# A change to a kernel

A Trainium2 kernel in raw Bass. Each change is traced through the code before it is run; then its result is given, and at the end why.

## The inputs

From the reference program:

~~~python
D_MODEL = 1024
BATCH = 1
SEQ = 1024
DEPTH = 1
HEAD_DIM = 64
D_MIX = D_MODEL
D_ATTN = D_MIX // 2
D_SGU = D_MIX - D_ATTN
N_ATTN_HEADS = D_ATTN // HEAD_DIM
N_SGU_GROUPS = D_SGU // HEAD_DIM
SGU_GROUP_DIM = D_SGU // N_SGU_GROUPS
D_IN_PROJ = 3 * D_ATTN + 2 * D_SGU
DILATED_BRANCHES = ((128, 1), (512, 4), (2048, 16))
SGU_CHUNK = 128
D_FF = 4 * D_MODEL
N_REL_BUCKETS = 32
REL_MAX_DISTANCE = 1024
RMS_EPS = 1e-6
LN_EPS = 1e-5
NEG_INF = -1e30
N_HEADS = 8
N_KV_HEADS = 2
ATTN_WIDTH = N_HEADS * HEAD_DIM
CONV_CH = D_MODEL - ATTN_WIDTH
N_IDX_HEADS = 8
IDX_DIM = 64
TOPK_MAX = 256
CONV_K = 31
D_FF_2 = 4 * D_MODEL
ROPE_THETA = 500000.0
Q_BLOCK = 128
EPS = 1e-6
SPLITS = (ATTN_WIDTH, N_KV_HEADS * HEAD_DIM, N_KV_HEADS * HEAD_DIM,
          N_IDX_HEADS * IDX_DIM, IDX_DIM, N_IDX_HEADS, 2 * CONV_CH)
D_IN = ATTN_WIDTH + 4 * N_KV_HEADS * HEAD_DIM // 2 + N_IDX_HEADS * IDX_DIM + IDX_DIM + N_IDX_HEADS + 2 * CONV_CH
_drawn_inputs = setup_inputs
def setup_inputs(seed=0):
    out = dict(first_inputs(seed))
    for name, value in second_inputs(seed + 1).items():
        if name != "x":
            out[name + "_2"] = value
    return out
def setup_inputs(seed=0):
    import zlib
    import numpy as np
    out = dict(_drawn_inputs(seed))
    spreads = {}
    factors = {'sgu_ln_b': 5.699,
     'b_ada_2': 6.038,
     'g_mix_2': 8.0,
     'conv_b_2': 56.694,
     'conv_norm_g_2': 44.689,
     'conv_norm_b_2': 64.0,
     'g_mlp_2': 8.0,
     'g_final_2': 8.408}
    for name, (base, spread) in spreads.items():
        noise = np.random.default_rng([zlib.crc32(name.encode()), seed]).standard_normal(out[name].shape)
        drawn = base * np.exp(spread * noise) if base else spread * noise
        out[name] = __import__('jax').numpy.asarray(drawn.astype(out[name].dtype))
    for name, factor in factors.items():
        out[name] = (out[name] * factor).astype(out[name].dtype)
    return out
~~~

## The kernel

This version passes the check below. Parts that the changes do not touch are left out, as marked.

~~~python
from contextlib import ExitStack
import numpy as np
import concourse.bass as bass
from concourse import mybir
F32 = mybir.dt.float32
F32R = mybir.dt.float32r
U32 = mybir.dt.uint32
U8 = mybir.dt.uint8
I32 = mybir.dt.int32
ACT = mybir.ActivationFunctionType
ALU = mybir.AluOpType
AX = mybir.AxisListType
P = 128
S = 1024
D = 1024
KT_N = D // P
# ... lines 17 to 40 left out
OUT1 = IN1 + N_IN1
FFN1 = OUT1 + 8
# ... lines 43 to 68 left out
A_XT = A_WLO + 8192
A_XH = A_XT + 32768
A_XL = A_XH + 32768
A_R = A_XL + 32768
N_STRIP = 512
N_TABLE = 2 * S + 2 * N_STRIP
N_SCORE = sum(P * (i + 1) for i in range(TOPK_TILE, NT))
def score_at(i):
    return sum(P * (j + 1) for j in range(TOPK_TILE, i))
# ... lines 78 to 142 left out
    def __init__(self, sem, n=0):
        self.sem, self.n = sem, n
# ... lines 145 to 151 left out
def build(nc, slabs, ada, xT, vecs, lnrow, sgu_wT, rel_bias, positions, consts, hot, outT, dbg=None):
# ... lines 153 to 155 left out
    def sem(name):
        return ctx.enter_context(nc.semaphore(name))
# ... lines 158 to 162 left out
    def small(name, n, dt=F32):
        t = at(name, [P, n], small_at[0], dt)
        small_at[0] += -(-4 * n // 32) * 32
        assert small_at[0] <= A_RAW
# ... lines 167 to 193 left out
    assert A_V + 8 * NT * ATT + 2 * S <= nc.sbuf_usable_end
# ... lines 195 to 211 left out
    ADA = [at(f"ADA{b}", [P, KT_N, P], A_R + 65536 + 4096 * b) for b in range(4)]
    RED = at("RED", [P, 12, P], A_XT + 15872)
# ... lines 214 to 221 left out
    assert A_R + 79872 + 4096 <= nc.sbuf_usable_end and A_WHI + 14336 + 2048 <= A_XT
# ... lines 223 to 243 left out
    assert o <= nc.sbuf_usable_end
# ... lines 245 to 251 left out
    assert A_COS + 12288 + 2 * 4224 <= nc.sbuf_usable_end
# ... lines 253 to 276 left out
    assert o <= A_XH
# ... lines 278 to 297 left out
    silc = small("silc", 8)
# ... lines 299 to 304 left out
    keep = small("keep", NQ, U32)
    mag = small("mag", NQ, U32)
    cand = small("cand", NQ, U32)
    thr = small("thr", NQ)
    above_mag = small("above_mag", NQ)
    eye = small("eye", CB)
    phase_b = small("phase_b", 4 * PHASES)
    raw_loaded = [sem(f"raw_loaded{b}") for b in range(2)]
    hi_ready, lo_ready = sem("hi_ready"), sem("lo_ready")
    slab_done = sem("slab_done")
    psum_free = [sem(f"psum_free{b}") for b in range(2)]
    params_loaded, sgu_loaded = sem("params_loaded"), sem("sgu_loaded")
    tile_loaded = [sem(f"tile_loaded{k}") for k in range(KT_N)]
    hot_loaded, tab_made, tab_stored = sem("hot_loaded"), sem("tab_made"), sem("tab_stored")
    tab_copied = sem("tab_copied")
    bias_loaded = [sem(f"bias_loaded{b}") for b in range(2)]
    x_hi, x_split = sem("x_hi"), sem("x_split")
    turned_in, turned, turn_out = sem("turned_in"), sem("turned"), sem("turn_out")
    sq_ready, sq_used = sem("sq_ready"), sem("sq_used")
    stat_ready, var_ready, root_ready = sem("stat_ready"), sem("var_ready"), sem("root_ready")
    rstd_ready, spread_ready, hf_ready = sem("rstd_ready"), sem("spread_ready"), sem("hf_ready")
    strip_loaded = [sem(f"strip_loaded{b}") for b in range(2)]
    row_loaded = [sem(f"row_loaded{b}") for b in range(2)]
    keys_rounded, queries_rounded, query_pad = sem("keys_rounded"), sem("queries_rounded"), sem("query_pad")
    operands_ready, ones_set = sem("operands_ready"), sem("ones_set")
    zeros_set, lows_ready = sem("zeros_set"), sem("lows_ready")
    values_ready = sem("values_ready")
    guard_scores, guard_taken = sem("guard_scores"), sem("guard_taken")
    row_ready, row_made = sem("row_ready"), sem("row_made")
    st_ready, st_taken, pt_ready, pt_used = sem("st_ready"), sem("st_taken"), sem("pt_ready"), sem("pt_used")
    sums_out = sem("sums_out")
    inverse_ready, att_scaled = sem("inverse_ready"), sem("att_scaled")
    least_scores, least_taken, shift_ready = sem("least_scores"), sem("least_taken"), sem("shift_ready")
    s2_ready, p2_ready, p2_used = sem("s2_ready"), sem("p2_ready"), sem("p2_used")
    sums2_out, inverse2_ready, att2_scaled = sem("sums2_out"), sem("inverse2_ready"), sem("att2_scaled")
    consts_ready, ones2_set = sem("consts_ready"), sem("ones2_set")
    eye_ready, wt_zero, wt_ready, wt_moved = sem("eye_ready"), sem("wt_zero"), sem("wt_ready"), sem("wt_moved")
    phases_ready, band_ready, conv_used, conv_out = sem("phases_ready"), sem("band_ready"), sem("conv_used"), sem("conv_out")
    conv_evicted = sem("conv_evicted")
    masks_made = sem("masks_made")
    first_scaled = sem("first_scaled")
    odd_ready, odd_used, even_ready, even_used = sem("odd_ready"), sem("odd_used"), sem("even_ready"), sem("even_used")
    stack_hi, stack_lo = sem("stack_hi"), sem("stack_lo")
    mixed_ready, mixed_mm, gated = sem("mixed_ready"), sem("mixed_mm"), sem("gated")
    dve_seq, act_seq, pool_seq = sem("dve_seq"), sem("act_seq"), sem("pool_seq")
    xre_loaded = [sem(f"xre_loaded{b}") for b in range(4)]
    xt_ready = sem("xt_ready")
    spilled, x_back = sem("spilled"), sem("x_back")
# ... lines 353 to 359 stand in the diff
    raw_copied = sem("raw_copied")
    ki_doubled, wi_turned, wi_ready = sem("ki_doubled"), sem("wi_turned"), sem("wi_ready")
    idx_scores, idx_relu, idx_added, idx_masked = sem("idx_scores"), sem("idx_relu"), sem("idx_added"), sem("idx_masked")
    v2_turned, v2_ready = sem("v2_turned"), sem("v2_ready")
    cu_raw, sig_ready, glu_ready = sem("cu_raw"), sem("sig_ready"), sem("glu_ready")
    conv_ready, conv_mean, conv_centred = sem("conv_ready"), sem("conv_mean"), sem("conv_centred")
    cand_ready, act_counted = sem("cand_ready"), sem("act_counted")
    unit_done, unit_hi, unit_lo, sums_made = sem("unit_done"), sem("unit_hi"), sem("unit_lo"), sem("sums_made")
    relued, squared, op_hi, op_lo, op_made = sem("relued"), sem("squared"), sem("op_hi"), sem("op_lo"), sem("op_made")
    bank_read, early_loaded = sem("bank_read"), sem("early_loaded")
    cleared, out_stored, mask01 = sem("cleared"), sem("out_stored"), sem("mask01")
    def V(name, k=0):
        c = VCOL[name] + k
        return vec[:, c:c + 1]
    flat = lambda t: t[:, :, :].rearrange("p a b -> p (a b)")
    Gf, TPf = [flat(t) for t in G], [flat(t) for t in TP]
    UNITS2 = [(i, r) for i in range(NT) for r in ((0, 1) if i < NT - 1 else (1, 0))]
    STEPS = [(u, c) for u, (i, r) in enumerate(UNITS2) for c in range(i + 1)]
    last_step = [max(n for n, (v, _) in enumerate(STEPS) if v == u) for u in range(len(UNITS2))]
    MIN_AHEAD = 2
    def least_by(n):
        u, c = STEPS[n]
        ahead, length = u + MIN_AHEAD, UNITS2[u][0] + 1
        return min(4 * ahead + 4 * (c + 1) // length, 4 * len(UNITS2))
    def mask_of(i):
        return MASKS[:, score_at(i):score_at(i + 1)]
    def diagonal(u):
        return (DGM if u < len(UNITS2) - 2 else DGM_LAST)[u % 2]
    def least_out(p):
        i = UNITS2[p // 4][0]
        return TPf[0][:, (p % 2) * HALF:(p % 2) * HALF + (i + 1) * P] if i < 4 else TPf[0][:, 0:(i + 1) * P]
    PE_TILES = 3
    PE_GROUPS = PHASES * PE_TILES
    FIRST_STEP, CONV_STEPS = 3, 54
    PHASES_OF_TILE, OUT_OF_TILE = 16 * PHASES * PHASES, 16 * PHASES * PHASES
    def band_of(n):
        return BAND[n % 3] if n < PHASES else BAND[3 + n % 2]
    def conv_by(n):
        total = BLOCKS * (PE_GROUPS - PHASES)
        return min(max(total * (n + 1 - FIRST_STEP) // CONV_STEPS, 0), total)
    def conv_end(n):
        return FIRST_STEP + CONV_STEPS * (n + 1 - PHASES) / (PE_GROUPS - PHASES)
    dve_taps = [(j, tap) for j in range(PE_TILES, 4) for tap in range(CONV_K)]
    TAPS_OF_UNIT = [0, 0, 0, 1, 1, 2, 1, 2, 2, 3, 2, 4, 4, 5, 4, 0] if dve_taps else [0] * 16
    assert sum(TAPS_OF_UNIT) == len(dve_taps)
    ACT_TILES, DVE_TILES = (1, 2, 5), (0, 3, 4)
    bits_beside = {m: 2 if m <= 10 and m != 5 else 3 for m in range(4, 17)}
    bits_beside[16] = BITS - sum(v for m, v in bits_beside.items() if m < 16)
    def halves(h):
        a, b = slice(0, DH), slice(DH, P)
        return (b, a) if h % 2 else (a, b)
    GUARD_AHEAD = 12
    GUARD_EARLY = 10
    PV_BEHIND = 3
    OPERAND_AT = (0, 1, 3, 4)
    ROUND_AT = 6
    def near_window(t):
        return min(max(P * t - DH, 0), S - 2 * P)
    def near_keys(back, t):
        return back[:, S - P * (t + 1):S - P * t]
    def far_keys(back, tile):
        c, a = divmod(tile, 2)
        first = S - 1 - c - 4 * (P * a + P - 1)
        return back[:, first:first + 4 * P - 3:4]
    by_class = lambda t: t.rearrange("p (u c) -> p c u", c=4)
    def near_queries(q, t):
        u0 = near_window(t) // 4
        return q.rearrange("p (c u) -> p c u", c=4)[:, :, u0:u0 + DH]
    def guard_out(p):
        return G[p % 2] if p < GUARD_EARLY else TP[0]
    def strip(h, d):
        s_ = STRIP[h % 2][:, 0, :] if d < 4 else STRIP[h % 2][:, 1, :]
        if d < 4:
            offs = [near_window(t) - P * t + P for t in (2 * d, 2 * d + 1)]
            dims = [[offs[1] - offs[0], 2], [1, 4], [4, DH]]
        else:
            offs = [P, 0]
            dims = [[-P, 2], [1, 2 * P]]
        return bass.AP(tensor=s_.tensor, offset=s_.offset + offs[0], ap=[list(s_.ap[0])] + dims)
    def taken(g):
        return psum_free[g % 2], g // 2 + 2
    def slabs_of(eng, g0, first, last, body):
        pairs = (last - first) // 2
        if pairs >= 2:
            with eng.Fori(0, pairs) as t:
                for j in range(2):
                    g = g0 + first + j
                    body(t * 2 + (first + j), t * 2 + g, g % 2, t + g // 2)
            first += 2 * pairs
        for m in range(first, last):
# ... lines 450 to 455 stand in the diff
    SQUARES_FROM, STAT_AT, MEANS_AT = len(STEPS) - 8, len(STEPS) - 3, FIRST_STEP + CONV_STEPS + 5
    SPREAD_AT = STAT_AT + 2
    LAST2 = len(UNITS2) - 1
    assert [u for u in range(len(UNITS2)) if last_step[u] + PV_BEHIND >= len(STEPS)] == [LAST2]
    def slab_of(unit):
        return FFN2 + FF_SLAB_AT[unit[:2]]
    def early(unit):
        return unit[0] == PAIR and unit[1] >= LAST_PART + 2 and unit[2] == 0
    def unit_source(unit):
        kind, n, v = unit
        if early(unit):
            return EARLY_RAW[:, n % 2, :]
        block = raw[slab_of(unit) % 2][:, :].rearrange("p (a n) -> p a n", n=UNIT_COLS)
        if kind == UP:
            return block[:, v, :]
        return WSUM[n % 2][:, SUM_OF[v], :] if v in SUM_OF else block[:, RAW_OF[v], :]
    def freed_by(r):
        return UNIT_AT[RING_UNITS[r - RING]] + 1
    PREPARE_AT = {}
    for r in range(FIRST_PREPARED, len(RING_UNITS)):
        step = max(freed_by(k) - 1 for k in range(RING, r + 1)) if r >= RING else -1
        PREPARE_AT.setdefault(step, []).append(r)
    def bank_of(pair, q):
        if q in (3, 5):
            return G[(FFN2 + UP_SLABS - 1) % 2][:, 1, :] if pair == PAIRS - 1 else TP[1][:, 1, :]
        if q == 2:
            return TP[1][:, 0, :]
        return G[(FFN2 + UP_SLABS - 2) % 2][:, pair % 2, :] if pair >= LAST_PART + 2 else TP[0][:, pair % 2, :]
    def tile_done(n):
        return UNIT_AT[(UP, n, 3)]
    def tile_step(n):
        return UNIT_AT[(UP, n + 1, 1)] if n % FF_TILES == 0 and n else tile_done(n)
    TILES_AT = {}
    for n in range(UP_SLABS):
        for stage in range(3):
            TILES_AT.setdefault(tile_step(n) + (stage if n < UP_SLABS - 1 else min(stage, 1)), []).append((n, stage))
    halves_of = lambda t: t.rearrange("p (a n) -> p a n", a=2)
    SQUARED_TILE = [t for p in range(FF_TILES) for t in (p + 4, p)]
    block = ctx.enter_context(nc.Block())
    @block.sync
    def _(sp):
        def load(g, b):
            sp.dma_start(raw[b][:, :], slabs[bass.ds(g, 1), :, :].rearrange("a p n -> p (a n)")
                         if not isinstance(g, int) else slabs[g, :, :]).then_inc(raw_loaded[b], 16)
        for k in range(KT_N):
            sp.dma_start(XT[:, k, :], xT_v[:, k, :]).then_inc(tile_loaded[k], 16)
        sp.dma_start(cst[:, :], consts).then_inc(params_loaded, 16)
        load(0, 0)
        sp.dma_start(vec[:, :], vecs).then_inc(params_loaded, 16)
        load(1, 1)
        first_loop, last_loop = (IN2 + 16 - 2) // 2, (OUT2 + 3 - 1) // 2
        assert IN2 % 2 == 0 and OUT2 % 2 == 1
        def next_slab(g):
            sp.wait_ge(lo_ready, g - 1)
            load(g, g % 2)
        def load_pairs(first, end):
            with sp.Fori(first, end) as t:
                for j in range(2):
                    sp.wait_ge(lo_ready, t * 2 + (1 + j))
                    load(t * 2 + (2 + j), j)
        def to_phases(j):
            sp.wait_ge(glu_ready, j + 1)
            sp.wait_ge(pool_seq, 3)
            sp.wait_ge(roped, 10)
            if j > 1:
                sp.wait_ge(conv_out, OUT_OF_TILE * (j - 1))
            for q in range(PHASES):
                for g in range(PHASES):
                    sp.dma_start(XP[j % 2][CB * q:CB * (q + 1), g, :], CUQ[CB * g:CB * (g + 1), j, q, :]).then_inc(phases_ready, 16)
        def to_channels(j, g):
            sp.wait_ge(conv_evicted, PHASES * j + g + 1)
            if j == 0:
                sp.wait_ge(conv_used, PHASES)
                sp.wait_ge(wt_moved, 1)
            for at_p in range(PHASES):
                p = PHASES - 1 - at_p
                sp.dma_start(YC[CB * g:CB * (g + 1), j, p * S // PHASES:(p + 1) * S // PHASES],
# ... lines 533 to 555 stand in the diff
        sp.wait_ge(guard_scores, NT * HEADS)
        next_slab(OUT1 + 1)
        load_pairs(OUT1 // 2, first_loop)
        next_slab(IN2 + 16)
        to_phases(0)
        next_slab(IN2 + 17)
        next_slab(IN2 + 18)
        to_phases(1)
        next_slab(OUT2)
        next_slab(OUT2 + 1)
        for j in range(PE_TILES):
            for g in range(PHASES):
                to_channels(j, g)
            if j + 2 < PE_TILES:
                to_phases(j + 2)
        next_slab(OUT2 + 2)
        load_pairs(last_loop, (FFN2 - 3) // 2 + 1)
        EARLY_AT = len(FF_SLABS) - 16
        for s in range(1, len(FF_SLABS)):
            kind, n = FF_SLABS[s]
            b = (FFN2 + s) % 2
            part, at_n = divmod(n, FF_TILES)
            first = FFN2 + 16 * (part // 2)
            if s < 4:
                sp.wait_ge(lo_ready, FFN2 + s - 1)
            else:
                sp.wait_ge(unit_lo, LAST_OF_SLAB[s - 2] + 1 - FIRST_PREPARED)
            if s == EARLY_AT:
                for e in range(2):
                    sp.dma_start(EARLY_RAW[:, e, :], slabs[FFN2 + 16 * GROUPS - 6 + e, :, HALF:HALF + UNIT_COLS]).then_inc(early_loaded, 16)
            if kind == UP:
                load(first + FF_TILES * (part % 2) + UP_ORDER[at_n], b)
            else:
                cols = slice(HALF * (part % 2), HALF * (part % 2 + 1))
                sp.dma_start(raw[b][:, :].rearrange("p (a n) -> p a n", a=2),
                             slabs[first + 8 + at_n:first + 8 + at_n + 5:4, :, cols].rearrange("a p n -> p a n")).then_inc(raw_loaded[b], 16)
        sp.wait_ge(out_stored, 16 * KT_N)
    @block.gpsimd
    def _(pool):
        pseq = Tally(pool_seq)
        pool.dma_start(HOT[0:33, :], hot).then_inc(hot_loaded, 16)
        pool.wait_ge(cleared, 1)
        pool.dma_start(RB[0:32, :], rel_bias).then_inc(hot_loaded, 16)
        pool.wait_ge(tab_copied, 1)
        pool.dma_start(tab_spill.rearrange("(h n) -> h n", h=HEADS), TAB[0:HEADS, :]).then_inc(tab_stored, 16)
        pool.wait_ge(tab_stored, 16)
        pool.wait_ge(x_split, KT_N)
        def load_bias(h):
            src = bass.AP(tensor=tab_spill.tensor, offset=h * N_TABLE + S - 896 - (P - 1),
                          ap=[[1, P], [1, 1920]])
            pool.dma_start(BIAS[h % 2][:, :], src).then_inc(bias_loaded[h % 2], 16)
        def load_strips(h):
            src = bass.AP(tensor=tab_spill.tensor, offset=h * N_TABLE + 2 * S, ap=[[1, P], [N_STRIP, 2], [1, 384]])
            pool.dma_start(STRIP[h % 2][:, :, :], src).then_inc(strip_loaded[h % 2], 16)
        pool.dma_start(SGW[:, :, :], sgu_wT.rearrange("p (g t) -> p g t", g=SGU_G)).then_inc(sgu_loaded, 16)
# ... lines 611 to 632 stand in the diff
        load_strips(0)
        load_strips(1)
        pool.wait_ge(lo_ready, OUT1)
        for b in range(2):
            other = halves(b)[1]
            one = ones[other, :].unsqueeze(1).broadcast_to([DH, NT, P])
            pool.tensor_tensor(QR[b][other, :].rearrange("p (t c) -> p t c", c=P), one, one, ALU.subtract).then_inc(query_pad, 1)
        pool.wait_ge(turned, 16)
        pool.wait_ge(slab_done, 1 + OUT1)
        for b in range(2):
            other = halves(b)[1]
            one = ones[other, :].unsqueeze(1).broadcast_to([DH, NT, P])
            for t in (KLO, QHR):
                pool.tensor_tensor(t[b][other, :].rearrange("p (t c) -> p t c", c=P), one, one, ALU.subtract).then_inc(zeros_set, 1)
        pool.wait_ge(zeros_set, 4)
        for b in range(2):
            row = halves(b)[1].start
            one = ones[row:row + 1, :].unsqueeze(1).broadcast_to([1, NT, P])
            pool.tensor_tensor(KLO[b][row:row + 1, :].rearrange("p (t c) -> p t c", c=P), one, one, ALU.mult).then_inc(ones_set, 1)
        def low_parts(h):
            own, other = halves(h)
            pool.wait_ge(ones_set, 4 if h else 2)
            if h:
                pool.wait_ge(values_ready, max(h, 2))
            if h > 2:
                pool.wait_ge(att_scaled, h - 2)
            in_class = lambda t: t.rearrange("p (c u) -> p c u", c=4)
            pool.wait_ge(operands_ready, 4 * h + 1)
            pool.tensor_tensor(in_class(QHL[h % 2][other, :]), by_class(QT[own, h // 2, :]),
                               in_class(QHL[h % 2][own, :].bitcast(F32)), ALU.subtract).then_inc(lows_ready, 1)
            pool.wait_ge(operands_ready, 4 * h + 2)
            pool.wait_ge(lows_ready, 2 * h + 1)
            pool.tensor_tensor(KLO[h % 2][own, ::-1], KT[own, h // 2, :], KH[h % 2][own, ::-1].bitcast(F32),
                               ALU.subtract).then_inc(lows_ready, 1)
            pool.wait_ge(lows_ready, 2 * h + 2)
        def scale_head(h):
            own = halves(h)[0]
            pool.wait_ge(inverse_ready, h + 1)
            pool.wait_ge(values_ready, min(h + 3, HEADS))
            if h:
                pool.wait_ge(att_scaled, h)
            pool.tensor_tensor(ATTN[h // 2][own, :], OL[h % 2][own, :], ATTN[h // 2][own, :], ALU.mult).then_inc(att_scaled, 1)
        def head_values(h):
            if h >= 2:
                pool.wait_ge(pt_used, NT * (h - 1))
            if h >= 3:
                pool.wait_ge(att_scaled, h - 2)
            pool.tensor_copy(VONE[h % 2][:, :, h % 2 * DH:(h % 2 + 1) * DH],
                             VV[:, :, h * DH:(h + 1) * DH]).then_inc(values_ready, 1)
# ... lines 682 to 722 left out
        pool.dma_start(POSI[:, :], positions.broadcast_to([P, S])).then_inc(pos_loaded, 16)
# ... lines 724 to 788 left out
        def weight_sums(pair):
# ... lines 790 to 795 left out
            pool.tensor_tensor(out[:, 0:2, :], quarter[:, 2, :].unsqueeze(1).broadcast_to([P, 2, UNIT_COLS]), quarter[:, 0:4:3, :],
# ... lines 797 to 808 left out
    def _(act):
# ... lines 810 to 852 left out
        act.activation(silc[:, :], vec[:, VCOL["c"]:VCOL["c"] + 8], ACT.Silu).then_inc(silc_ready, 1)
# ... lines 854 to 882 left out
        def round_queries(h):
# ... lines 884 to 886 left out
            else:
                act.wait_ge(lo_ready, OUT1)
# ... lines 889 to 941 left out
        def dilated_attention():
# ... lines 943 to 947 left out
            for n in range(NT * HEADS):
# ... lines 949 to 955 left out
                if n == NT * (HEADS - 1) + 1:
                    act.wait_ge(st_ready, NT * (HEADS - 1))
                    hi(OUT1, OUT1 % 2, OUT1 // 2)
# ... lines 959 to 969 left out
            hi(OUT1 + 1, (OUT1 + 1) % 2, (OUT1 + 1) // 2)
# ... lines 971 to 980 left out
        act.wait_ge(slab_done, 1 + OUT1)
# ... lines 982 to 996 left out
        out_squares(OUT1, ACC)
# ... lines 998 to 1012 left out
        def ffn(g0, which):
            def group(grp, last=False):
# ... lines 1015 to 1040 left out
            group(0)
            with act.Fori(1, GROUPS - 1) as grp:
                group(grp)
            group(GROUPS - 1, last=True)
# ... lines 1045 to 1061 left out
        act.wait_ge(mod_ready, 1)
# ... lines 1063 to 1088 left out
        def count_signs(bits):
            for _ in range(bits):
# ... lines 1091 to 1111 left out
        for m in range(5, N_IN2):
# ... lines 1113 to 1120 left out
            count_signs(bits_beside.get(m, 0))
# ... lines 1122 to 1261 left out
        for r in PREPARE_AT.get(-1, ()):
            unit_high(r)
        for at_u, (kind, n, v) in enumerate(FF_UNITS):
            for r in PREPARE_AT.get(at_u, ()):
# ... lines 1266 to 1268 left out
            for tile, stage in TILES_AT.get(at_u, ()):
# ... lines 1270 to 1277 left out
    def _(pe):
# ... lines 1279 to 1312 left out
        def fill(n, g):
            pe.wait_ge(lo_ready, g + 1)
            pe.wait_ge(psum_free[g % 2], g // 2 + 1)
            for _ in range(n):
# ... lines 1317 to 1320 left out
        def idle_products(n, k):
            for _ in range(n):
# ... lines 1323 to 1339 left out
        def norm_spread():
            t_rstd.wait(pe, 1)
            for t in range(NT):
                last = pe.matmul(TP[0][:, t // 4, t % 4 * P:(t % 4 + 1) * P], rstd[:, t:t + 1].broadcast_to([P, P]), ident,
# ... lines 1344 to 1414 left out
        def guard(p):
# ... lines 1416 to 1428 left out
            for _ in range(2 if p < NT else 1):
# ... lines 1430 to 1512 left out
        product_pair(OUT1, XH, XL, x_split, 8, order=(4, 5, 6, 7, 0, 1, 2, 3))
        slabs_of(pe, OUT1, 2, 8, x1)
        norm(FFN1, 22)
        def ffn(g0, which, xbase):
            def group(grp, m0=0):
# ... lines 1518 to 1523 left out
            if which == 0:
                product(g0 + 2, g0 % 2, g0 // 2 + 1, XH, XL, before_last=lambda: norm_stat(KT_N, SSQ))
                norm_spread()
                group(0, 3)
            else:
                group(0, 2)
            with pe.Fori(1, GROUPS - 1) as grp:
                group(grp)
            group(GROUPS - 1)
        ffn(FFN1, 0, 16)
        norm(IN2, 24, SSQF, SQF)
        def modulation_sums(first, end):
            pe.wait_ge(red_back, 16)
            for a in range(first, end):
                pe.matmul(TP[1][:, 1, a:a + 1], RED_BACK[:, a, :], ones[:, 0:1], start=True, stop=True).then_inc(mod_col, 1)
# ... lines 1539 to 1550 left out
        pe.wait_ge(mod_ready, 1)
        modulation_sums(32, N_ADA)
# ... lines 1553 to 1575 left out
        pe.wait_ge(mod_ready, 2)
# ... lines 1577 to 1637 left out
        def scores_by_key2(n):
# ... lines 1639 to 1650 left out
            pe.matmul(out, mask, UNIT[:, :].unsqueeze(1).broadcast_to([P, 4, P]), start=False, stop=True).then_inc(s2_ready, 1)
# ... lines 1652 to 1753 left out
        def last_fill(n):
            for _ in range(n):
# ... lines 1756 to 1762 left out
    def _(dve):
# ... lines 1764 to 1783 left out
        def add_square(k, sq=SQ, ssq=SSQ):
# ... lines 1785 to 1787 left out
            else:
                t_squ.wait(dve)
                t_squ.inc(dve.tensor_tensor(ssq[:, :], ssq[:, :], sq[k % 2][:, :], ALU.add))
        def reciprocal_root():
# ... lines 1792 to 1795 left out
            seq(dve.tensor_scalar(aa[:, :], aa[:, :], -0.5, 1.5, ALU.mult, ALU.add))
        def norm(width, eps, tiles=KT_N, sq=SQ, ssq=SSQ, first=0, stat=TP[1], between=None, last_on_pe=False, summed=None, ahead=None):
# ... lines 1798 to 1809 left out
            t_var.inc(dve.tensor_scalar(var[:, :], stat[:, 0, 0:NT], 1.0 / width, eps, ALU.mult, ALU.add))
# ... lines 1811 to 1816 left out
        def split_norm(scale, bias, base):
            def low(k):
# ... lines 1819 to 1822 left out
                else:
                    dve.scalar_tensor_tensor(out=XL[:, k, :], in0=HF[k % 2][:, :], scalar=bias(k), in1=hi_part,
                                             op0=ALU.add, op1=ALU.subtract).then_inc(x_split, 1)
# ... lines 1826 to 1834 left out
        def residual(src, gain, n0, behind=None):
            for k in range(KT_N):
# ... lines 1837 to 1839 left out
                t_xt.inc(dve.tensor_tensor(XT[:, k, :], src[:, k, :], XRE[:, k % 4, :], ALU.add))
                if behind and k:
                    behind(k - 1)
            if behind:
                behind(KT_N - 1)
        for k in range(KT_N):
            add_square(k)
        dve.wait_ge(tab_made, 1)
        for b, made in enumerate((Gf[0], Gf[1], TPf[0])):
            last = dve.tensor_scalar(TAB[0:HEADS, b * S:(b + 1) * S], made[0:HEADS, :], -1.0, None, ALU.mult)
        last.then_inc(tab_copied, 1)
        dve.wait_ge(params_loaded, 32)
        norm(D, RMS_EPS, first=KT_N, ahead=lambda: (lo(0, 0), lo(1, 1)))
        dve.wait_ge(tab_stored, 16)
        split_norm(lambda k: V("g_pre_mix", k), None, 0)
        def only_lo(m, g, b, h):
            lo(g + 1, 1 - b)
        def turned_tile(n):
            dve.wait_ge(turned, n + 1)
            dve.tensor_copy(NAT[:, n // 4, :, (n % 4) * P:(n % 4 + 1) * P],
                            TPf[n % 2].rearrange("p (t c) -> p t c", t=NT)).then_inc(turn_out, 1)
        mv3 = mv[:, :].rearrange("p (t c) -> p t c", c=2)
        def sgu_norm():
            dve.wait_ge(turn_out, 8)
            for t in range(NT):
                seq(dve.bn_stats(bn6[:, 6 * t:6 * t + 6], NAT[:, 1, t, :]))
                last = dve.bn_aggr(mv[:, 2 * t:2 * t + 2], bn6[:, 6 * t:6 * t + 6])
            seq(last)
            t_var.inc(dve.tensor_scalar(var[:, :], mv3[:, :, 1], SGU_EPS, None, ALU.add))
            t_var.wait(dve)
            reciprocal_root()
            seq(dve.tensor_tensor(rstd[:, :], y0[:, :], aa[:, :], ALU.mult))
            for t in range(NT):
                last = dve.tensor_scalar(NAT[:, 1, t, :], NAT[:, 1, t, :], mv3[:, t, 0:1], rstd[:, t:t + 1],
                                         ALU.subtract, ALU.mult)
            seq(last)
        def sgu_affine(r, op):
            last = dve.tensor_tensor(NAT[:, 1, :, :], NAT[:, 1, :, :],
                                     LNG[:, r, :].unsqueeze(1).broadcast_to([P, NT, ATT]), op)
            if r == 0:
                seq(last)
            else:
                last.then_inc(mixed_ready, 1)
        def gate(g):
            dve.wait_ge(mixed_mm, g + 1)
            z = NAT[:, 0, :, g * DH:(g + 1) * DH]
            dve.scalar_tensor_tensor(out=z, in0=TP[g % 2][:, 0, :].rearrange("p (n c) -> p n c", n=NT),
                                     scalar=V("sgu_b", g), in1=z, op0=ALU.add, op1=ALU.mult).then_inc(gated, 1)
        def turned_values(j):
# ... lines 1889 to 1899 stand in the diff
            if m == 11:
                sgu_affine(0, ALU.mult)
            if m == 12:
                sgu_affine(1, ALU.add)
# ... lines 1904 to 1911 stand in the diff
        def turned_lo(k0, n, base, xbase, between=None):
            for k in range(n):
                if between:
                    between(k)
                dve.wait_ge(turned, base + k + 1)
                dve.wait_ge(x_hi, xbase + k + 1)
                dve.tensor_tensor(XL[:, k0 + k, :], TPf[(base + k) % 2], XH[:, k0 + k, :].bitcast(F32),
                                  ALU.subtract).then_inc(x_split, 1)
        def guard(p):
            h, i = divmod(p, NT)
            if i == 0:
                dve.wait_ge(bias_loaded[h % 2], 16 * (h // 2 + 1))
                if h >= 2:
                    dve.wait_ge(row_made, h - 1)
            dve.wait_ge(guard_scores, p + 1)
            dve.wait_ge(guard_taken, p)
            col = NT * (h % 2) + i
            dve.tensor_tensor_reduce(out=JUNK1[:, :], in0=flat(guard_out(p)), in1=BIAS[h % 2][:, 896 - i * P:896 - i * P + S], scale=1.0,
                                     scalar=HIGHEST, op0=ALU.add, op1=ALU.min,
                                     accum_out=nega[:, col:col + 1]).then_inc(guard_taken, 1)
        def biased(n):
            h, d = divmod(n, NT)
            if d == 0:
                dve.wait_ge(strip_loaded[h % 2], 16 * (h // 2 + 1))
            dve.wait_ge(st_ready, n + 1)
            if n >= 4:
                dve.wait_ge(pt_used, n - 3)
            split = (lambda t: t.rearrange("p (j c u) -> p j c u", j=2, c=4)) if d < 4 else (
                lambda t: t.rearrange("p (j u) -> p j u", j=2))
            dve.tensor_tensor(split(PT[n % 4][:, :]), split(G[n % 4 // 2][:, n % 2, :]), strip(h, d), ALU.subtract).then_inc(st_taken, 1)
        def dilated_attention():
            guard(0)
            guard(1)
            turned_lo(4, 4, 16, 8, lambda k: guard(k + 2))
            for p in range(6, GUARD_AHEAD):
                guard(p)
            for n in range(NT * HEADS):
                biased(n)
                if n + GUARD_AHEAD < NT * HEADS:
                    guard(n + GUARD_AHEAD)
                if n == NT * HEADS - 5:
                    lo(OUT1, OUT1 % 2)
            lo(OUT1 + 1, (OUT1 + 1) % 2)
        dilated_attention()
        dve.wait_ge(pt_used, NT * HEADS)
        for k in range(4):
            dve.wait_ge(x_hi, 12 + k + 1)
            if k == 2:
                dve.wait_ge(att_scaled, HEADS)
            dve.tensor_tensor(XL[:, k, :], ATTN[k], XH[:, k, :].bitcast(F32), ALU.subtract).then_inc(x_split, 1)
        for m in range(8):
            g = OUT1 + m
# ... lines 1964 to 1975 left out
        dve.tensor_tensor(SSQ[:, :], ACC[:, 0, :], ACC[:, 1, :], ALU.add).then_inc(sq_used, 2)
        t_squ.n += 2
        for k in range(2, KT_N):
# ... lines 1979 to 1982 left out
            t_squ.inc(dve.tensor_tensor(SSQ[:, :], SSQ[:, :], ACC[:, k, :], ALU.add))
# ... lines 1984 to 1989 left out
        def angles(m):
# ... lines 1991 to 1993 left out
            if m in (9, 12):
                quarter = 0.25 if m == 9 else 0.0
                seq(dve.tensor_scalar(ROUND[:, :], TURN[:, :], float(1 / (2 * np.pi)), quarter, ALU.mult, ALU.add))
                seq(dve.tensor_scalar(ROUND[:, :], ROUND[:, :], MAGIC, MAGIC, ALU.add, ALU.subtract))
            if m in (10, 13):
                src, tab = TURN, ANG[m // 13]
                for c in (C1, C2, C3):
                    seq(dve.scalar_tensor_tensor(out=tab[:, :], in0=ROUND[:, :], scalar=-c, in1=src[:, :], op0=ALU.mult,
                                                 op1=ALU.add))
                    src = tab
            if m in (11, 14):
                quarter, tab = (0.25, ANG[0]) if m == 11 else (0.0, ANG[1])
                seq(dve.tensor_scalar(tab[:, :], tab[:, :], float(2 * np.pi * quarter), 3.1415925, ALU.add, ALU.min))
                dve.tensor_scalar(tab[:, :], tab[:, :], -3.1415925, None, ALU.max).then_inc(angle_ready, 1)
        def ffn(g0, which, scale):
            def group(grp, first=False, last=False):
                for m in range(16):
# ... lines 2011 to 2041 left out
                    else:
# ... lines 2043 to 2049 left out
                        else:
                            ins = dve.scalar_tensor_tensor(out=XT[:, m - 8, :], in0=Gf[b], scalar=scale(m - 8),
                                                           in1=XT[:, m - 8, :], op0=ALU.mult, op1=ALU.add)
# ... lines 2053 to 2055 left out
            group(0, first=(which == 0))
            with dve.Fori(1, GROUPS - 1) as grp:
                group(grp)
            group(GROUPS - 1, last=True)
        ffn(FFN1, 0, lambda k: 1.0)
        norm(D, RMS_EPS, KT_N, SQF, SSQF, first=7, between=lambda: lo(IN2 + 1, (IN2 + 1) % 2), last_on_pe=True)
        def add_even(k):
            if k % 2 == 0:
# ... lines 2064 to 2066 left out
                else:
                    dve.wait_ge(even_used, k // 2)
                    dve.tensor_tensor(SSQ[:, :], SSQ[:, :], SQ[0][:, :], ALU.add).then_inc(even_used, 1)
        residual(XT, lambda k: V("g_post_ffn", k), 2, add_even)
        def modulation(cols, norm_gain, at_scl, summed):
            dve.wait_ge(mod_col, summed)
            seq(dve.tensor_tensor(mod[:, cols], TP[1][:, 1, cols], vec[:, VCOL["b_ada"] + cols.start:VCOL["b_ada"] + cols.stop], ALU.add))
            dve.scalar_tensor_tensor(out=scl[:, at_scl:at_scl + 8], in0=mod[:, 3 * at_scl + 8:3 * at_scl + 16], scalar=1.0,
                                     in1=vec[:, VCOL[norm_gain]:VCOL[norm_gain] + 8], op0=ALU.add, op1=ALU.mult).then_inc(mod_ready, 1)
        norm(D, RMS_EPS, first=KT_N, summed=(odd_used, 4), ahead=lambda: modulation(slice(0, ADA_FIRST), "g_mix", 0, 32))
        dve.wait_ge(mod_ready, 1)
        split_norm(lambda k: scl[:, k:k + 1], lambda k: mod[:, k:k + 1], 24)
        modulation(slice(ADA_FIRST, N_ADA), "g_mlp", 8, N_ADA)
        def rope(m, dst):
# ... lines 2081 to 2085 left out
            dve.tensor_tensor(dst, dst, T1[:, :], ALU.add).then_inc(roped, 1)
# ... lines 2087 to 2095 left out
        for i in range(TOPK_TILE, NT):
            sc = SC[:, score_at(i):score_at(i + 1)]
            for h in range(HEADS):
# ... lines 2099 to 2103 left out
                else:
                    dve.wait_ge(idx_added, n)
                    dve.scalar_tensor_tensor(out=sc, in0=r, scalar=w, in1=sc, op0=ALU.mult, op1=ALU.add).then_inc(idx_added, 1)
# ... lines 2107 to 2109 left out
        def count(which, op, level):
            for r, n in enumerate(which):
                if r >= 2:
                    dve.wait_ge(dve_seq, d.n - 1)
                _, i, sc = tiles[n]
                d.inc(dve.tensor_scalar(JUNK[:, r % 2, 0:P * (i + 1)], sc, level(n), None, op, ALU.add,
                                        accum_out=cnt[:, n:n + 1]))
            d.wait(dve)
        def select_sign():
# ... lines 2119 to 2121 left out
            for n, i, sc in tiles:
                below = P * (i + 1) - TOPK + 1
                last = dve.tensor_scalar(need[:, n:n + 1], sgn[:, n:n + 1], float(TOPK - below), float(below),
                                         ALU.mult, ALU.add)
            seq(last)
            for n, i, sc in tiles:
                k = 2 if n in ACT_TILES else 1
                dve.tensor_scalar(most[:, n:n + 1], need[:, n:n + 1], -float(k), float(P * (i + 1) + k - 1),
                                  ALU.mult, ALU.add)
            dve.memset(mag[:, :], 0)
            seq(dve.tensor_scalar(sgn[:, :], sgn[:, :], 2.0, -1.0, ALU.mult, ALU.add))
# ... lines 2133 to 2142 left out
        def select_next():
            half_ulp = 2.0 ** -24 * (1 + 2.0 ** -23)
            magf = mag[:, :].bitcast(F32)
            seq(dve.scalar_tensor_tensor(out=above_mag[:, :], in0=magf, scalar=half_ulp, in1=magf, op0=ALU.mult,
                                         op1=ALU.add))
# ... lines 2148 to 2152 left out
        def mask_step(i, k):
# ... lines 2154 to 2163 left out
            elif k == 2:
                d.inc(dve.tensor_tensor_scan(rank, equal, equal, 0.0, ALU.add, ALU.max))
            elif k == 3:
                d.inc(dve.tensor_scalar(out_of, sc, thr[:, n:n + 1], None, ALU.is_le, ALU.add, accum_out=cnt[:, n:n + 1]))
            elif k == 4:
                seq(dve.tensor_scalar(need[:, n:n + 1], cnt[:, n:n + 1], BIG, (TOPK - w) * BIG, ALU.mult, ALU.add))
# ... lines 2170 to 2189 left out
        def band(n):
# ... lines 2191 to 2200 left out
            dve.tensor_tensor(band_of(n)[:, :, :], eye[:, :].unsqueeze(1).broadcast_to([P, PHASES * BLOCKS, CB]),
                              WT[j > 0][:, j, g, :].unsqueeze(2).broadcast_to([P, PHASES * BLOCKS, CB]), ALU.mult).then_inc(band_ready, 1)
        bits = list(range(BITS - 1, -1, -1))
        select_sign()
        for _ in range(bits_beside[4]):
            select_bit(bits.pop(0))
        for m in range(5, 19):
# ... lines 2208 to 2220 left out
            for _ in range(bits_beside.get(m, 0)):
# ... lines 2222 to 2236 left out
        def least_taken_by(p):
# ... lines 2238 to 2246 left out
            dve.tensor_tensor_reduce(out=JUNK2[:, 0:(i + 1) * P], in0=least_out(p), in1=bias, scale=1.0, scalar=HIGHEST,
                                     op0=ALU.add, op1=ALU.min, accum_out=least_col[:, p:p + 1]).then_inc(least_taken, 1)
# ... lines 2249 to 2251 left out
        def conv_taps(first, end):
            for k in range(first, end):
# ... lines 2254 to 2256 left out
                if tap == 0:
                    dve.wait_ge(phases_ready, PHASES_OF_TILE)
                    ins = dve.tensor_scalar(so_far, src, w, V("conv_b", j), ALU.mult, ALU.add)
                elif tap < CONV_K - 1:
                    dve.wait_ge(dve_seq, tap_done[j])
                    ins = dve.scalar_tensor_tensor(out=so_far, in0=src, scalar=w, in1=so_far, op0=ALU.mult, op1=ALU.add)
                else:
# ... lines 2264 to 2267 left out
                    ins = dve.scalar_tensor_tensor(out=in_time(YC[:, j, :]), in0=of_time(src), scalar=w, in1=of_time(so_far),
                                                   op0=ALU.mult, op1=ALU.add)
# ... lines 2270 to 2278 left out
        for u in range(-MIN_AHEAD, len(UNITS2)):
            ahead = u + MIN_AHEAD
            taps, done = TAPS_OF_UNIT[u] if u >= 0 else 0, sum(TAPS_OF_UNIT[:max(u, 0)])
# ... lines 2282 to 2307 left out
        for j in range(4):
            dve.scalar_tensor_tensor(out=YC[:, j, :], in0=TPf[0], scalar=-1.0 / ATT, in1=YC[:, j, :], op0=ALU.mult,
                                     op1=ALU.add).then_inc(conv_centred, 1)
# ... lines 2311 to 2329 left out
        for m in range(8):
# ... lines 2331 to 2335 left out
            dve.scalar_tensor_tensor(out=XT[:, m, :], in0=Gf[g % 2], scalar=mod[:, 16 + m:17 + m], in1=XT[:, m, :],
                                     op0=ALU.mult, op1=ALU.add).then_inc(psum_free[g % 2], 1)
# ... lines 2338 to 2343 left out
        def read_bank(pair, q):
# ... lines 2345 to 2352 left out
            dve.scalar_tensor_tensor(out=out, in0=bank_of(pair, q), scalar=mod[:, 40 + m:41 + m], in1=out, op0=ALU.mult,
                                     op1=ALU.add).then_inc(bank_read, 1)
        def operand_low(n, stage):
# ... lines 2356 to 2368 left out
            elif n % 2 and stage == 1:
                dve.wait_ge(squared, n + 1)
                dve.wait_ge(op_lo, lows + 2)
                dve.tensor_tensor(halves_of(left), halves_of(left), own[:, HALF:S].unsqueeze(1).broadcast_to([P, 2, HALF]),
                                  ALU.add).then_inc(op_made, 1)
# ... lines 2374 to 2381 left out
        for r in PREPARE_AT.get(-1, ()):
            unit_low(r)
        for at_u, (kind, n, v) in enumerate(FF_UNITS):
            for pair, q in READS_AT.get(at_u, ()):
                read_bank(pair, q)
            for r in PREPARE_AT.get(at_u, ()):
                unit_low(r)
            for tile, stage in TILES_AT.get(at_u, ()):
# ... lines 2390 to 2393 left out
        norm(D, RMS_EPS, KT_N, SQF, SSQF, first=6, last_on_pe=True)
# ... lines 2395 to 2405 left out
def kernel(**inputs):
# ... lines 2407 to 2442 left out
    arrays = {
        "slabs": slabs, "ada": in_slabs(a["w_ada_2"][0]), "xT": a["x"][0].T,
        "vecs": np.concatenate([packed[name] for name, _ in VECS], axis=1),
# ... lines 2446 to 2459 left out
~~~

## The check

Each version is built for the chip and then run in the instruction-level simulator with its race detector on. The run must end, and the outputs must be finite and agree with the reference within bounds. A version can fail by a data race, a semaphore race, a deadlock, NaN or inf, wrong values, a read of memory that it has not written, or a refusal by the build. The simulator fills memory that was never written with NaN and refuses most reads of bytes that still belong to an earlier tile.

## Change 1, to the kernel above

~~~diff
--- before.py
+++ after.py
@@ -353,7 +353,8 @@
     usq_ready, u_hi, u_split = sem("usq_ready"), sem("u_hi"), sem("u_split")
     ada_loaded = [sem(f"ada_loaded{b}") for b in range(4)]
     red_spilled, red_back = sem("red_spilled"), sem("red_back")
-    ada_part, ada_red, mod_col, mod_ready = sem("ada_part"), sem("ada_red"), sem("mod_col"), sem("mod_ready")
+    ada_part, even_red, odd_red = sem("ada_part"), sem("even_red"), sem("odd_red")
+    mod_col, mod_ready = sem("mod_col"), sem("mod_ready")
     silc_ready = sem("silc_ready")
     pos_loaded, angle_ready, rope_ready = sem("pos_loaded"), sem("angle_ready"), sem("rope_ready")
     swapped, roped = sem("swapped"), sem("roped")
@@ -450,6 +451,8 @@
             g = g0 + m
             body(m, g, g % 2, g // 2)
     N_ADA, ADA_FIRST, ADA_PER_SLAB = 48, 16, 3
+    ODD_OF_SLAB = {3: 1, 4: 2, 5: 1, 6: 2, 7: 2, 8: 1, 9: 2, 12: 3, 13: 2, 14: 2, 15: 2, 16: 2, 17: 2}
+    assert 2 * sum(ODD_OF_SLAB.values()) == N_ADA
     N_HF_BEFORE_OUT = 8 * 3 + 4
     PAIR_LAG = 2
     in_time = lambda t: t.rearrange("p (q n) -> p n q", q=PHASES)
@@ -533,23 +536,23 @@
                              XP[j % 2][CB * at_p:CB * (at_p + 1), g, 0:S // PHASES]).then_inc(conv_out, 16)
         def ada_load(a):
             if a >= 4:
-                sp.wait_ge(ada_red, a - 3)
+                sp.wait_ge((even_red, odd_red)[a % 2], (a - 4) // 2 + 1)
             else:
                 sp.wait_ge(x_split, KT_N)
             sp.dma_start(ADA[a % 4][:, :, :].rearrange("p k n -> p (k n)"), ada[a, :, :]).then_inc(ada_loaded[a % 4], 16)
         def sums_spill(group):
-            sp.wait_ge(ada_red, 4 * group + 4)
+            sp.wait_ge(even_red, 2 * group + 2)
+            sp.wait_ge(odd_red, 2 * group + 2)
             sp.dma_start(red_spill[group, :, :], RED[:, 4 * (group % 3):4 * (group % 3) + 4, :].rearrange("p a n -> p (a n)")
                          ).then_inc(red_spilled, 16)
-        next_slab(2)
+        for g in range(2, 5):
+            next_slab(g)
         for a in range(N_ADA):
-            if a % ADA_PER_SLAB == 0:
-                next_slab(3 + a // ADA_PER_SLAB)
+            if a % ADA_PER_SLAB == 0 and 5 + a // ADA_PER_SLAB < OUT1:
+                next_slab(5 + a // ADA_PER_SLAB)
             ada_load(a)
             if a % 4 == 3 and a >= 7:
                 sums_spill(a // 4 - 1)
-        for g in range(3 + N_ADA // ADA_PER_SLAB, OUT1):
-            next_slab(g)
         sums_spill(N_ADA // 4 - 1)
         sp.wait_ge(guard_scores, NT * (HEADS - 1))
         next_slab(OUT1)
@@ -611,22 +614,25 @@
         for r in range(2):
             pool.dma_start(LNG[:, r, :], lnrow[r:r + 1, :].broadcast_to([P, ATT])).then_inc(sgu_loaded, 16)
         load_bias(0)
+        def scaled(a):
+            pool.wait_ge(ada_loaded[a % 4], 16 * (a // 4 + 1))
+            pool.tensor_tensor(ADA[a % 4][:, :, :], ADA[a % 4][:, :, :], silc[:, :].unsqueeze(2).broadcast_to([P, KT_N, P]),
+                               ALU.mult).then_inc(ada_part, 1)
         def part_sums(a):
-            tile, at_a = ADA[a % 4], 3 * a
-            pool.wait_ge(ada_loaded[a % 4], 16 * (a // 4 + 1))
-            pool.tensor_tensor(tile[:, :, :], tile[:, :, :], silc[:, :].unsqueeze(2).broadcast_to([P, KT_N, P]),
-                               ALU.mult).then_inc(ada_part, 1)
-            pool.wait_ge(ada_part, at_a + 1)
+            tile, before = ADA[a % 4], 2 * a
+            pool.wait_ge(ada_part, before + 1)
             pool.tensor_tensor(tile[:, 0:4, :], tile[:, 0:4, :], tile[:, 4:8, :], ALU.add).then_inc(ada_part, 1)
-            pool.wait_ge(ada_part, at_a + 2)
+            pool.wait_ge(ada_part, before + 2)
             pool.tensor_tensor(tile[:, 0:2, :], tile[:, 0:2, :], tile[:, 2:4, :], ALU.add).then_inc(ada_part, 1)
-            pool.wait_ge(ada_part, at_a + 3)
+            pool.wait_ge(ada_part, before + 3)
             if a >= 12:
                 pool.wait_ge(red_spilled, 16 * (a // 4 - 2))
-            pool.tensor_tensor(RED[:, a % 12, :], tile[:, 0, :], tile[:, 1, :], ALU.add).then_inc(ada_red, 1)
+            pool.tensor_tensor(RED[:, a % 12, :], tile[:, 0, :], tile[:, 1, :], ALU.add).then_inc(even_red, 1)
         pool.wait_ge(silc_ready, 1)
-        for a in range(N_ADA):
+        for a in range(0, N_ADA, 2):
+            scaled(a)
             part_sums(a)
+            scaled(a + 1)
         pool.wait_ge(red_spilled, 4 * N_ADA)
         load_bias(1)
         pool.wait_ge(gated, SGU_G)
@@ -1889,11 +1895,20 @@
             for which in (1, 0):
                 dve.wait_ge(turned, 8 + 2 * j + 2 - which)
                 dve.tensor_copy(VV[:, which * NT:(which + 1) * NT, j * P:(j + 1) * P], TPf[1 - which].rearrange("p (t c) -> p t c", t=NT)).then_inc(turn_out, 1)
+        def odd_sum(a):
+            dve.wait_ge(ada_part, 2 * a + 2)
+            if a >= 12:
+                dve.wait_ge(red_spilled, 16 * (a // 4 - 2))
+            dve.tensor_reduce(RED[:, a % 12, :], ADA[a % 4][:, :, :].rearrange("p k n -> p n k"), AX.X, ALU.add).then_inc(odd_red, 1)
+        next_odd = 1
         for m in range(20):
             if 0 < m < N_IN1 - 1:
                 lo(IN1 + m + 1, (m + 1) % 2)
             if 2 <= m < 10:
                 turned_tile(m - 2)
+            for _ in range(ODD_OF_SLAB.get(m, 0)):
+                odd_sum(next_odd)
+                next_odd += 2
             if m == 10:
                 sgu_norm()
                 dve.wait_ge(sgu_loaded, 48)
@@ -1904,8 +1919,10 @@
             if 13 <= m < 17:
                 gate(2 * m - 26)
                 gate(2 * m - 25)
+            if m == 18:
+                dve.wait_ge(even_red, N_ADA // 2)
+                dve.wait_ge(odd_red, N_ADA // 2)
             if m >= 18:
-                dve.wait_ge(ada_red, N_ADA)
                 turned_values(m - 18)
         turned_values(2)
         turned_values(3)
~~~

### Trace

1. Hunks in order.
 - Semaphores: `ada_red` becomes `even_red` and `odd_red`.
 - `ODD_OF_SLAB` gives the number of odd sums per DVE slab step.
 - Sync queue: `ada_load` waits by parity, `sums_spill` waits on both semaphores, slabs 2 to 4 load first, and the slab load inside the loop is `5 + a // 3`.
 - Pool: `scaled` is split out, the tree sum runs for even `a` only, and `ada_part` gains 2 per `a` instead of 3.
 - DVE: new `odd_sum` reads `ADA[a % 4]` and writes `RED[:, a % 12, :]`, called in the `m` loop. The wait at `m >= 18` becomes two waits at `m == 18`.

2. Names and semaphore count. Every printed use of `ada_red` (declaration, `ada_load`, `sums_spill`, `part_sums`, DVE) is replaced. Unseen lines are not judged. The printed declarations come to about 151 semaphores before the change, and the change adds one more; the skill's 256 is for the whole core, of which some are reserved.

3. `ada_part` counts. For the pair (0,1): `scaled(0)` gives 1, the two adds give 2 and 3, `scaled(1)` gives 4. `part_sums(0)` waits for 1, 2, 3, and `odd_sum(1)` waits for `2*1+2` = 4. Pair (22,23): it starts from 44, waits for 45, 46, 47, and 23 waits for 48. Pair (46,47): it starts at 92, and 47 waits for 96, the final total. Every constant fits.

4. Can `scaled(a + 2)` supply the increment that `odd_sum(a + 1)` expects from `scaled(a + 1)`, since nothing waits between them on Pool? Completion needs all eight cores, and each core does its share of the earlier instruction before the later one, so the later one cannot complete first. The count 2a+4 therefore includes `scaled(a + 1)`. Cross-core stale reads do not arise: the products and adds within a tile are separated by the waits of step 3, and successive `scaled` calls touch different tiles.

5. Reuse of an ADA tile. Load 4 waits `even_red >= 1` (a=0), load 5 `odd_red >= 1` (a=1), load 7 `odd_red >= 2` (1 and 3), load 8 `even_red >= 3` (0, 2, 4), load 47 `odd_red >= 22` (last is 43). For an even tile, the last reader is the add that increments `even_red`. For an odd tile, it is the reduce that increments `odd_red`. Each overwrite follows the last reader.

6. RED slots. Group 0 holds a=0..3, so two even and two odd: `2 * group + 2` = 2. Group 11 needs 24 of each, the totals. Slot reuse: a=13 waits 16 (spill 0), a=25 waits 64 (spills 0 to 3, of which 3 holds slots 0 to 3), a=47 waits 144 (spill 8, holding a=32..35; 35 has slot 11). Groups and slots match. For a below 12, DVE's write follows `ada_part`, hence `ada_loaded`, hence `x_split` at `KT_N`.

7. Could a partly landed spill be hidden by a later one on the shared `red_spilled`? At a=13 spill 1 may already be issued (it follows load 11), and the skill warns about mixed counts for DMAs sharing a semaphore. Spill 1 follows `sp.wait_ge(odd_red, 2 * group + 2)` at 4, meaning sums through a=7, several loads and reductions after spill 0 was issued. The distance is unchanged from the tree-sum version, whose Pool wait had the same form; DVE adds a second waiter with the same threshold. It remains a small doubt, not a finding of this change.

8. Slab order. `lo(IN1 + m + 1...)` for m up to 18 with `range(20)` puts OUT1 at 20, which agrees with `load_pairs(OUT1 // 2, ...)` beginning at slab 22. The new sequence loads 2, 3, 4, then 5..19 at a=0,3,..,42; at a=45 slab 20 is skipped. Nothing is lost or doubled. `next_slab(g)` keeps its `lo_ready >= g - 1`.

9. Does DVE block in `odd_sum` on a load that sits behind a slab whose `lo` comes later on DVE? Load `a` follows `next_slab(5 + a//3)`, which needs `lo_ready >= 4 + a//3`; at step m, `lo` has brought it to m+2. The condition is a//3 <= m-2.
 - m=3: a=1, 0<=1. m=4: up to 5, 1<=2. m=5: 7, 2<=3. m=6: 11, 3<=4.
 - m=7: 15, 5<=5. m=8: 17, 5<=6. m=9: 21, 7<=7.
 - m=12: 27, 9<=10. m=13: 31, 10<=11. m=14: 35, 11<=12. m=15: 39, 13<=13. m=16: 43, 14<=14.
 - m=17: 47; its last slab is 19, needing 18, against 19.
 Tight equalities at 7, 9, 15 and 16, all met because `lo` precedes `odd_sum` in the step.

10. The reverse: does `lo(m+1)` wait for a slab behind loads or spills that need an odd sum DVE has not yet reached? Slab m+1 comes after loads up to 3(m-4)-1.
 - m=8: loads to 11 need a=7 (done at m=5); spill 1 also needs 7.
 - m=11: loads to 20 need 15; spill 3 needs 15, done at m=7.
 - m=12: load 23 needs 19, spill 4 needs 19, done at m=9.
 - m=14: load 29 needs 25, spill 5 needs 23; both done at m=12.
 - m=16: load 35 needs 31, spill 7 needs 31; done at m=13.
 - m=18: load 41 needs 37 (m=15), spill 8 needs 35.
 No cycle. Within a step: m=4, load 5 needs only odd 1 (m=3). m=9, load 21 needs 17 (m=8). m=7, load 15 needs 11 (m=6). m=12, load 27 needs 23, which is first in that step.

11. Spills needed inside an odd sum: m=9's a=21 needs 48, so spill 2 at load 15, wanting odd 11 (m=6). m=17's a=47 needs spill 8, after load 39, wanting 35 (m=14). Pool waits only on loads, spills and `silc_ready`. The latter's ACT line stands ahead of the later definitions; its exact surroundings are left out. The counts of `ODD_OF_SLAB` add to 24, ending at a=47.

12. The wait at `m == 18`: 24 of each, all issued by m=17, and `lo(19)` stands before it. `turned_values` still comes after all readers of ADA, so anything it writes over those tiles is ordered. Step 19 and the later calls follow in DVE order. Pool's `red_spilled >= 192` before `load_bias(1)` equals 12 spills, and the last is issued after the loop.

13. Operand legality. `odd_sum` reads `[P, 128, 8]` of SBUF float32 with inner step 128 elements, all within the partition, and reduces the innermost axis to `[P, 128]` in RED. Dim 0 stays the partitions, the output shape fits, and float32 addition is exact enough for a sum of eight products. The positional order `AX.X, ALU.add` is not confirmed by another printed `tensor_reduce`; the printed lines give no reason to refuse it. The values equal the former tree sum up to rounding.

14. DVE neighbours: the sum touches neither NAT nor PSUM and does not move `dve_seq`, so `seq` counts are intact. The next reader of RED is the DMA, held by `odd_red`.

15. Weighing: no certain fault. The riskiest new access is DVE's read of an odd ADA tile, closed by `dve.wait_ge(ada_part, 2 * a + 2)`; the riskiest ordering, the tight slab schedule, closes by steps 9 and 10. Residual doubt lies in the shared spill semaphore and the unseen builder signature. The forecast is that the version passes.

Verdict before the run: it passes the check (chance of passing: 86 in 100).

### Result

The version passed the check. It also gave the right result on a Trainium2 chip.

## Why change 1 passed

A near version deadlocked:

~~~text
DeadlockException: Deadlock detected!
simulate(): machine quiescent with 10 timeline(s) still parked — deadlock:
  Core 0: SP waits for DVE, DVE waits for ACT, ACT waits for SP.
  The program has branches, so an instruction said to be still to come may never run.
  Core 0: SP is stuck at I-324 (DMACopy, kernel.py:542): odd_red (Sem211) is 11 and must be >= 12. DVE I-16330 (TensorReduce, kernel.py:1903) would add 1, but comes 2 instructions after I-16327, where DVE is stuck; 12 more instructions would add to it.
[cut]
~~~

From that version to this one:

~~~diff
--- before.py
+++ after.py
@@ -546,13 +546,12 @@
             sp.dma_start(red_spill[group, :, :], RED[:, 4 * (group % 3):4 * (group % 3) + 4, :].rearrange("p a n -> p (a n)")
                          ).then_inc(red_spilled, 16)
-        next_slab(2)
+        for g in range(2, 5):
+            next_slab(g)
         for a in range(N_ADA):
-            if a % ADA_PER_SLAB == 0:
-                next_slab(3 + a // ADA_PER_SLAB)
+            if a % ADA_PER_SLAB == 0 and 5 + a // ADA_PER_SLAB < OUT1:
+                next_slab(5 + a // ADA_PER_SLAB)
             ada_load(a)
             if a % 4 == 3 and a >= 7:
                 sums_spill(a // 4 - 1)
-        for g in range(3 + N_ADA // ADA_PER_SLAB, OUT1):
-            next_slab(g)
         sums_spill(N_ADA // 4 - 1)
         sp.wait_ge(guard_scores, NT * (HEADS - 1))
~~~

The weakest place is the SP queue, which issues slab loads, `ada_load` and `sums_spill` in program order while each has waits that DVE must meet. Here slabs 2 to 4 go first, and `next_slab(5 + a // ADA_PER_SLAB)` issues slab 13 at a=24. Ahead of it stand loads up to 23. The last odd one, 23, needs `odd_red` 10, that is a=19, done at m=9. DVE's `lo` for slab 13 at m=12 can therefore proceed.

In the near version, `next_slab(3 + a // ADA_PER_SLAB)` put slab 13 at a=30, behind load 27. That load waits for `odd_red` at `(27 - 4) // 2 + 1` = 12. Through m=9 `ODD_OF_SLAB` gives 1+2+1+2+2+1+2 = 11. The twelfth sum, a=23, comes at m=12, after `lo(IN1 + m + 1, (m + 1) % 2)`. The message fits: "odd_red (Sem211) is 11 and must be >= 12", SP stuck at I-324, and the next `TensorReduce` 2 instructions behind DVE's stop at I-16327. It does not name the DVE wait; likely it is that `lo`, waiting through ACT for slab 13.

The deciding rule comes from code and message: a queued wait must not need a sum that the consuming engine reaches only after data queued behind that wait.

The trace in hindsight. The forecast was right. Step 10 decided it: "m=12: load 23 needs 19", done at m=9, is the place where the near version stopped on load 27. Its other figures and those of step 9 recount correctly.

Step 4 says "nothing waits between them on Pool", but `scaled(a + 2)` begins with `pool.wait_ge(ada_loaded[a % 4]`, a wait on another tile's load. Step 11 says Pool "waits only on loads, spills and `silc_ready`"; `part_sums` also waits on `ada_part`.

Step 8's slab 20 for `OUT1` was inferred, since `N_IN1` is not printed. Step 13 left the `tensor_reduce` argument order open, which the pass settles. Step 7's shared `red_spilled` doubt drew no report in the check; neither run proves it for every chip timing.

To carry over. When work moves onto an engine that also consumes a queue's loads, check for each queued wait that the sum it needs comes before that engine first needs anything queued behind the wait; here two slabs more of prefetch decided it.
